# A change to a kernel

A Trainium2 kernel in raw Bass. Each change is traced through the code before it is run; then its result is given, and at the end why.

## The inputs

From the reference program:

~~~python
D_MODEL = 2048
BATCH = 1
SEQ = 512
DEPTH = 1
NSA_HEADS = 16
NSA_GROUPS = 4
NSA_HPG = NSA_HEADS // NSA_GROUPS
NSA_DIM = 64
NSA_WIDTH = NSA_HEADS * NSA_DIM
KV_WIDTH = NSA_GROUPS * NSA_DIM
N_KV_STREAMS = 6
CMP_BLOCK = 32
CMP_STRIDE = 16
CMP_HIDDEN = 256
SEL_BLOCK = 64
SEL_TOPK = 16
WINDOW = 512
QUERY_BLOCK = 128
SGU_GROUPS = 8
SGU_GROUP_DIM = 128
SGU_WIDTH = SGU_GROUPS * SGU_GROUP_DIM
SGU_CHUNK = 128
N_BRANCHES = 2
MEM_TOKENS = 256
MEM_HEADS = 4
MEM_DIM = 128
MEM_WIDTH = MEM_HEADS * MEM_DIM
FFN_HIDDEN = (8 * D_MODEL + 3 * 256 - 1) // (3 * 256) * 256
NORM_EPS = 1e-6
MASK_VALUE = -1e30
FORCED_SCORE = 1e6
IN_SPLITS = (NSA_WIDTH, N_KV_STREAMS * KV_WIDTH, NSA_HEADS * 3, SGU_WIDTH, SGU_WIDTH, N_BRANCHES * D_MODEL)
IN_WIDTH = sum(IN_SPLITS)
kernel_name = "hybrid_nsa_sgu_gated_block"
~~~

The reference program's inputs, by name, type and shape:

~~~text
x: float32 [1, 512, 2048]
mem: float32 [1, 256, 2048]
norm_mix_g: float32 [1, 2048]
w_in: float32 [1, 2048, 8752]
cmp_pe_k: float32 [1, 32, 64]
cmp_k_w1: float32 [1, 2048, 256]
cmp_k_b1: float32 [1, 256]
cmp_k_w2: float32 [1, 256, 64]
cmp_pe_v: float32 [1, 32, 64]
cmp_v_w1: float32 [1, 2048, 256]
cmp_v_b1: float32 [1, 256]
cmp_v_w2: float32 [1, 256, 64]
sgu_ln_g: float32 [1, 1024]
sgu_ln_b: float32 [1, 1024]
sgu_ws: float32 [1, 8, 128, 128]
sgu_b: float32 [1, 8, 128]
w_proj_a: float32 [1, 1024, 2048]
w_proj_b: float32 [1, 1024, 2048]
w_mix_out: float32 [1, 2048, 2048]
norm_cross_g: float32 [1, 2048]
norm_mem_g: float32 [1, 2048]
w_mq: float32 [1, 2048, 512]
w_mkv: float32 [1, 2048, 1024]
w_mo: float32 [1, 512, 2048]
norm_ffn_g: float32 [1, 2048]
w_ffn_in: float32 [1, 2048, 11264]
w_ffn_out: float32 [1, 5632, 2048]
norm_final_g: float32 [2048]
~~~

## The kernel

This version passes the check below. Parts that the changes do not touch are left out, as marked.

~~~python
import concourse.bass as bass
from concourse import mybir
from contextlib import ExitStack
F32 = mybir.dt.float32
F32R = mybir.dt.float32r
BF16 = mybir.dt.bfloat16
ACT = mybir.ActivationFunctionType
ALU = mybir.AluOpType
AX = mybir.AxisListType
P = 128
T = 512
TC = T // P
D = 2048
DK = D // P
MEM = 256
MC = MEM // P
HEADS, GROUPS, HD = 16, 4, 64
# ... lines 18 to 21 left out
SG = 8
MH = 4
# ... lines 24 to 28 left out
KIB = 1024
# ... lines 30 to 35 left out
class Phase:
    def __init__(self, prev, panels, quarters=4, groups=1, dmas=1):
# ... lines 38 to 54 left out
    def group(self, i, u):
        return self.group0 + self.ng * (2 * i + u)
    def at(self, p):
        return p // 2, p % 2
# ... lines 59 to 72 left out
    at, left, spent = [], list(range(tiles)), 0
    for step, cost in enumerate(costs):
# ... lines 75 to 84 left out
    ph, prev = {}, None
# ... lines 86 to 95 left out
def build(nc, x, mem, norm_mix_g, w_in, cmp_pe_k, cmp_k_w1, cmp_k_b1, cmp_k_w2, cmp_pe_v, cmp_v_w1,
# ... lines 97 to 99 left out
    PH = plan()
    ds = bass.ds
    with ExitStack() as ctx:
        def sem(name):
            return ctx.enter_context(nc.semaphore(name))
        base = (nc.sbuf_base + 63) // 64 * 64
        A = base + 32 * KIB
        B = A + 64 * KIB
        B2 = B + 32 * KIB
        C = B + 64 * KIB
        K = C + 40 * KIB
        def at(name, shape, dt, offset):
            return nc.alloc_sbuf_tensor_at(name, shape, dt, offset=offset)
# ... lines 113 to 115 left out
        act_hi = at("act_hi", [P, DK, T], F32R, A)
        act_lo = at("act_lo", [P, DK, T], F32R, A + 32 * KIB)
        x_rows = at("x_rows", [P, TC, D], F32, B)
        junk = at("junk", [P, D], F32, B2)
        small_rows = at("small_rows", [116, P], F32, C)
        kv_src = at("kv_src", [P, 2, GROUPS, T], F32, B2)
        blocks = [at(f"blocks_{s}", [P, 16, GROUPS, NCMP], F32, B2 + (16 + 8 * s) * KIB) for s in range(2)]
        w1 = [at(f"w1_{s}", [P, 16, CMP_HID], F32, B + 16 * KIB * s) for s in range(2)]
        hid_t = [at(f"hid_t_{s}", [P, 2, GROUPS * NCMP], F32, C + (16 + s) * KIB) for s in range(2)]
        vt = at("vt", [P, 2, T], F32, B2)
        gate_t = at("gate_t", [48, T], F32, B2 + 4 * KIB)
        q_t = at("q_t", [P, 8, T], F32, C)
        v_kv = at("v_kv", [P, 2, TC, 256], F32, C + 16 * KIB)
        k_t = at("k_t", [HD, 2, GROUPS, T], F32, C + 24 * KIB)
        qs = at("qs", [HD, HPG, T], F32, B)
# ... lines 131 to 133 left out
        o_parts = at("o_parts", [P, 2, 2, 3, HD], F32, B + 24 * KIB)
# ... lines 135 to 137 left out
        ws_rows = at("ws_rows", [P, SG, P], F32, B)
# ... lines 139 to 147 left out
        ws_t = at("ws_t", [P, SG, P], F32, C + 32 * KIB)
        rows_bc = at("rows_bc", [P, 2, 3, P], F32, C + 36 * KIB)
        gate_in = at("gate_in", [P, 2, 2, T], F32, C)
# ... lines 151 to 153 left out
        mem_rows = at("mem_rows", [P, MC, D], F32, C + 20 * KIB)
        x_cols = at("x_cols", [P, 2, TC, P], F32, C + 36 * KIB)
        mem_cols = at("mem_cols", [P, 2, MC, P], F32, C + 8 * KIB)
        xt = at("xt", [P, DK, T], F32, B)
        sq = at("sq", [P, 2, T], F32, C)
        sumsq = at("sumsq", [P, T], F32, C + 4 * KIB)
        rms_bc = at("rms_bc", [P, T], F32, C + 6 * KIB)
# ... lines 161 to 176 left out
        gated = at("gated", [P, T], F32, C + 32 * KIB)
# ... lines 178 to 183 left out
        spot = [K]
        def const(name, shape, dt=F32):
            size = mybir.dt.size(dt)
            for n in shape[1:]:
                size *= n
            t = at(name, shape, dt, spot[0])
            spot[0] += (size + 31) // 32 * 32
            return t
        ident = const("ident", [P, P])
# ... lines 193 to 196 left out
        valid = const("valid", [P, 1])
        eps = const("eps", [P, 1])
        cols = const("cols", [P, 116])
        ss = const("ss", [P, TC])
        rstd = const("rstd", [P, TC])
        bn = const("bn", [P, TC, 2, 6])
        mv_stat = const("mv_stat", [P, TC, 2])
        ln_rstd = const("ln_rstd", [P, TC])
        ln_shift = const("ln_shift", [P, TC])
        gates = const("gates", [P, TC, 48])
        kc_t = const("kc_t", [HD, GROUPS * NCMP])
        vc = const("vc", [NCMP, GROUPS, HD])
        vcg = const("vcg", [NCMP, HD])
        w2 = const("w2", [P, 2, 2, HD])
# ... lines 211 to 216 stand in the diff
        merge_dram = nc.dram_tensor("merge_gates", [2 * DK * P, T], F32, kind="Internal").ap()
        raw_landed = [sem("raw_landed0"), sem("raw_landed1")]
# ... lines 219 to 221 left out
        banks_read = sem("banks_read")
# ... lines 223 to 239 left out
        ws_masked = sem("ws_masked")
        ws_turned = sem("ws_turned")
        ws_ready = sem("ws_ready")
# ... lines 243 to 257 left out
        kv_turned = sem("kv_turned")
        kv_rows_done = sem("kv_rows_done")
# ... lines 260 to 271 left out
        gates_open = sem("gates_open")
# ... lines 273 to 286 left out
        gates_landed = [sem("gates_landed0"), sem("gates_landed1")]
# ... lines 288 to 291 left out
        mem_landed = sem("mem_landed")
# ... lines 293 to 304 left out
        norm_inv = sem("norm_inv")
        xg_done = sem("xg_done")
        xg_hi = sem("xg_hi")
        xg_lo = sem("xg_lo")
        mvt_turned = sem("mvt_turned")
        mv_ready = sem("mv_ready")
# ... lines 311 to 317 left out
        m_pv = sem("m_pv")
        mo_hi_done = sem("mo_hi_done")
# ... lines 320 to 326 stand in the diff
        y_done = sem("y_done")
        y_turned = sem("y_turned")
# ... lines 329 to 331 left out
        def wait(eng, s, value):
            if not isinstance(value, int) or value > 0:
                eng.wait_ge(s, value)
        def runs(eng, n, body, peel=False):
            if peel:
                body(0)
            if n - peel > 0:
                with eng.Fori(1 if peel else 0, n) as i:
                    body(i)
# ... lines 341 to 346 left out
        GATE_TILES = 8 * DK
        HEAD_START = 3 * 3 * T
# ... lines 349 to 356 stand in the diff
        wo_v = w_mix_out[0].rearrange("(k p) n -> p k n", p=P)
        mq_v = w_mq[0].rearrange("(k p) n -> p k n", p=P)
# ... lines 359 to 365 left out
        def _(sp):
            def panel(ph, i, u, parts):
                s = ph.slot(u)
                wait(sp, split_done, ph.quarter(i, u) - ph.nq)
                for k0, k1, src in parts:
                    sp.dma_start(raw[:, s, k0:k1, 0:src.shape[2]], src).then_inc(raw_landed[s], 16)
# ... lines 372 to 376 left out
            for c in range(0, TC, 2):
                sp.dma_start(x_rows[:, c], x_v[:, c]).then_inc(x_landed[c], 16)
            columns(PH["c"], w_in_v, C_KV, peel=True)
            sp.wait_ge(turned, DK)
            for s, w in enumerate((cmp_k_w1, cmp_v_w1)):
                sp.dma_start(w1[s][:], w[0].rearrange("(k p) n -> p k n", p=P)).then_inc(w1_landed, 16)
# ... lines 383 to 389 left out
            ph = PH["ab"]
            def ab(i):
# ... lines 392 to 405 stand in the diff
                for u in range(2):
                    n = i * 2 + u
                    panel(ph, i, u, [(0, 16, wo_v[:, :, ds(n * P, P)])])
                    wait(sp, quarters_done, ph.quarter(i, u) - ph.nq)
                    sp.dma_start(x_cols[:, u], x_v[:, :, ds(n * P, P)]).then_inc(xcol_landed[u], 16)
            runs(sp, ph.n // 2, wo, peel=True)
            columns(PH["mk"], mkv_v, 0)
# ... lines 413 to 415 left out
            def mo(i):
                for u in range(2):
                    panel(ph, i, u, [(4 * j, 4 * j + 4, mo_v[:, :, ds((i * 2 + u) * 512 + j * P, P)]) for j in range(4)])
# ... lines 419 to 428 left out
            for c in range(TC):
                sp.wait_ge(y_done, c + 1)
                sp.dma_start(out_v[:, c], y_rows[:, c]).then_inc(stored, 16)
            sp.wait_ge(stored, 16 * TC)
        @block.tensor
        def _(pe):
# ... lines 435 to 446 left out
            def group(ph, i, u, hi, lo, n=T, m=P, extra=None, ready=None):
                g = ph.group(i, u)
                b = (ph.group0 + u) % 2
                wait(pe, banks_read, g - 1)
                dst = bank[b][0:m, 0:n]
                for q in range(ph.nq):
                    if extra and q == ph.nq - 1:
                        extra(dst)
                    if ready:
                        pe.wait_ge(ready[0], ready[1] + 4 * q + 4)
                    quarter(ph, i, u, q, dst, hi, lo, q == 0, q == ph.nq - 1, 4 * q, m)
# ... lines 458 to 495 left out
            for g in range(GROUPS):
                for hh in range(2):
                    mm = pe.matmul(bank[3][0:NCMP, g * HD:(g + 1) * HD], hid_t[1][:, hh, g * NCMP:(g + 1) * NCMP],
                                   w2[:, 1, hh], start=hh == 0, stop=hh == 1)
            mm.then_inc(cmp_out, 1)
            ph = PH["v"]
            pe.wait_ge(cmp_ready, 2)
            def kv_values(i):
# ... lines 504 to 517 stand in the diff
                mm = pe.transpose(bank[2][:, c * 48:(c + 1) * 48], gate_t[:, c * P:(c + 1) * P], ident[0:48, 0:48])
            mm.then_inc(kv_turned, 1)
            pe.wait_ge(gates_done, 1)
            ph = PH["merge"]
            def attention(j):
                n0 = j * ITEMS
                def gate_tiles(tiles):
                    for k in tiles:
                        p, t = divmod(k, DK)
                        if t == 0:
                            pe.wait_ge(banks_read, j * 8 + ph.group0 + p - 1)
# ... lines 529 to 533 left out
                for step in range(STEPS):
                    tiles = TILES_AT[step]
# ... lines 536 to 572 left out
                    if 0 <= step - PV_LAG < ITEMS:
# ... lines 574 to 582 left out
                        else:
                            for kj in range(qi + 1):
                                mm = pe.matmul(o, prob_t[:, t % 3, kj], v_kv[:, b - 1, kj, ds(j * HD, HD)], start=kj == 0, stop=kj == qi)
                        mm.then_inc(pv_done, 1)
                    if step >= OT_LAG and (step - OT_LAG) % 6 == 0:
                        unit = (step - OT_LAG) // 6
                        qi = unit % TC
                        pe.wait_ge(o_summed, j * UNITS + unit + 1)
                        if unit >= 2:
# ... lines 592 to 601 stand in the diff
                wait(pe, v_rows_done, n - 1)
                for c in range(TC):
                    mm = pe.transpose(bank[2 + u][:, c * P:(c + 1) * P], sv_t[:, u, c * P:(c + 1) * P], ident[:])
                mm.then_inc(v_turned, 1)
            def sgu_v(i):
                for u in range(2):
# ... lines 608 to 614 stand in the diff
            def mix(n, u):
                pe.wait_ge(vn_done, n + 1)
                wait(pe, mix_copied, n - 1)
                if isinstance(n, int) and n < 2:
                    pe.wait_ge(v_rows_done, SG)
                for c in range(TC):
                    mm = pe.matmul(bank[2 + u][:, c * P:(c + 1) * P], vn[:, u, c], ws_t[:, ds(n, 1), :],
# ... lines 622 to 632 left out
            def ab(i):
                for u in range(2):
                    for a, (h, l) in enumerate(((oa_hi, oa_lo), (ob_hi, ob_lo))):
                        wait(pe, banks_read, ph.group(i, u) + a - 1)
                        dst = bank[(ph.group0 + a) % 2][:]
# ... lines 638 to 643 left out
            def wo(i):
                for u in range(2):
# ... lines 646 to 649 left out
                    group(ph, i, u, hi16, lo16, extra=residual,
                          ready=(merge_lo_done, 0) if isinstance(i, int) and u == 0 else None)
# ... lines 652 to 654 left out
                    for c in range(MC):
                        mm = pe.transpose(bank[2 + u][:, c * P:(c + 1) * P], mem_cols[:, u, c], ident[:])
                    mm.then_inc(mem_turned, 1)
            runs(pe, ph.n // 2, wo, peel=True)
# ... lines 659 to 672 stand in the diff
                    group(ph, i, u, hm_h, hm_l, n=MEM)
                    pe.wait_ge(banks_read, ph.group(i, u) + 1)
                    wait(pe, mv_ready, i * 2 + u - 1)
                    for c in range(MC):
# ... lines 677 to 684 stand in the diff
                    h, q = divmod(step, 4)
# ... lines 686 to 691 stand in the diff
                    h, qi = divmod(t, TC)
                    if qi == 0:
# ... lines 694 to 709 stand in the diff
                    for c in range(MC):
                        mm = pe.matmul(bank[6 + h % 2][:, qi * P:(qi + 1) * P], mv_rows[:, c, h * P:(h + 1) * P],
                                       m_prob_t[:, t % 3, c], start=c == 0, stop=c == MC - 1)
                    mm.then_inc(m_pv, 1)
            pe.wait_ge(mo_lo_done, MH)
            ph = PH["mo"]
            def mo(i):
                for u in range(2):
                    for j in range(4):
# ... lines 719 to 725 stand in the diff
                for t in range(TC):
                    mm = pe.transpose(bank[2 + u][:, t * P:(t + 1) * P], x_out[:, u, t * P:(t + 1) * P], ident[:])
                mm.then_inc(y_turned, 1)
            tiles = 0
            for c, nk in enumerate(FFN_CHUNKS):
                ph = PH[f"f{c}"]
# ... lines 732 to 737 stand in the diff
                last = c == len(FFN_CHUNKS) - 1
                def fo(i):
                    for u in range(2):
                        group(ph, i, u, lambda k: ff_hi[:, k], lambda k: ff_lo[:, k],
                              ready=(ff_lo_done, tiles - nk) if isinstance(i, int) and u == 0 else None)
                        if last and not (isinstance(i, int) and i == 0 and u == 0):
                            turn_out(i * 2 + u - 1, 1 - u)
                runs(pe, ph.n // 2, fo, peel=True)
# ... lines 746 to 751 left out
        def _(dve):
            def split(ph, i, u, width=P, quarters=None):
                s = ph.slot(u)
                for q in quarters or range(ph.nq):
                    if q == 0:
                        dve.wait_ge(raw_landed[s], ph.landed(i, u))
                    n = ph.quarter(i, u) + q
                    wait(dve, quarters_done, n - ph.nq + 1)
                    src = raw[:, s, 4 * q:4 * q + 4, 0:width]
                    dve.tensor_copy(w_hi[:, q, :, 0:width], src).then_inc(hi_done, 1)
                    dve.wait_ge(hi_done, n + 1)
                    dve.tensor_tensor(w_lo[:, q, :, 0:width], src, w_hi[:, q, :, 0:width].bitcast(F32), ALU.subtract).then_inc(split_done, 1)
            def split_all(ph, start=0, peel=False):
                def body(i):
                    for u in range(2):
                        split(ph, i, u)
                if start == 0:
                    runs(dve, ph.n // 2, body, peel)
                else:
                    with dve.Fori(start, ph.n // 2) as i:
                        body(i)
# ... lines 773 to 860 left out
            dve.scalar_tensor_tensor(out=ln_shift[:], in0=mv_stat[:, :, 0], scalar=-1.0, in1=ln_rstd[:],
                                     op0=ALU.mult, op1=ALU.mult).then_inc(ln_ready, 1)
# ... lines 863 to 868 left out
            def mem_low(n, u):
                dve.wait_ge(mem_hi, n + 1)
                dve.scalar_tensor_tensor(out=hm_lo[:, ds(n, 1), :], in0=bank[2 + u][:, 0:MEM],
                                         scalar=cols[:, ds(n + G_MEM, 1)], in1=hm_hi[:, ds(n, 1), :].bitcast(F32),
                                         op0=ALU.mult, op1=ALU.subtract).then_inc(mem_lo, 1)
# ... lines 874 to 878 left out
            runs(dve, ph.n // 2, wo, peel=True)
            def inverse(n, buf):
                dve.wait_ge(norm_root, n + 1)
                dve.reciprocal(buf[:], buf[:]).then_inc(norm_inv, 1)
                dve.wait_ge(norm_inv, n + 1)
            def normed(k, done, gain):
                wait(dve, xg_hi, done + k - 1)
                wait(dve, xg_lo, done + k - 1)
                dve.scalar_tensor_tensor(out=xg[:, k % 2], in0=xt[:, k], scalar=cols[:, gain + k:gain + k + 1],
# ... lines 888 to 907 stand in the diff
                    dve.wait_ge(m_qk, t + 1)
                    wait(dve, m_exp, t - 3)
                    dve.tensor_reduce(neg_max[:, t % 4:t % 4 + 1], bank[2 + t % 2][:, 0:MEM], AX.X, ALU.max, negate=True).then_inc(m_max, 1)
                    dve.wait_ge(m_exp, t + 1)
                    dve.reciprocal(coef[:, 0, t % 3:t % 3 + 1], den[:, 0, t % 3:t % 3 + 1]).then_inc(m_inv, 1)
# ... lines 913 to 924 stand in the diff
                    dve.tensor_tensor(mo_lo[:, h], bank[6 + h % 2][:], mo_hi[:, h].bitcast(F32), ALU.subtract).then_inc(mo_lo_done, 1)
# ... lines 926 to 938 stand in the diff
            dve.wait_ge(norm_root, 3)
            dve.reciprocal(rstd[:], ss[:]).then_inc(rstd_done, 1)
# ... lines 941 to 943 left out
            for c in range(TC):
                dve.scalar_tensor_tensor(out=y_rows[:, c], in0=y_rows[:, c], scalar=rstd[:, c:c + 1], in1=final_g_bc[:],
                                         op0=ALU.mult, op1=ALU.mult).then_inc(y_done, 1)
        @block.scalar
        def _(act):
# ... lines 949 to 960 left out
            for s, w in enumerate((cmp_k_w2, cmp_v_w2)):
                act.dma_start(w2[:, s], w[0].rearrange("(k p) n -> p k n", p=P)).then_inc(sgu_landed, 16)
# ... lines 963 to 982 left out
            def cmp_streams(i):
                for u in range(2):
                    src = result(ph, i, u)
# ... lines 986 to 988 left out
                    a.then_inc(banks_read, 1)
            runs(act, ph.n // 2, cmp_streams)
            ph = PH["q"]
            def queries(i):
                for u in range(2):
                    act.activation(q_t[:, ds(i * 2 + u, 1), :], result(ph, i, u)[:], ACT.Copy, scale=HD ** -0.5).then_inc(banks_read, 1)
            runs(act, ph.n // 2, queries)
            for s in range(2):
                for hh in range(2):
                    act.wait_ge(hid_done, 2 * s + hh + 1)
                    act.activation(hid_t[s][:, hh], bank[4 + 2 * s + hh][:, 0:GROUPS * NCMP], ACT.Gelu_apprx_tanh,
                                   bias=cols[:, B1_K + 2 * s + hh:B1_K + 2 * s + hh + 1]).then_inc(hid_act, 1)
            ph = PH["k"]
            def keys(i):
                for u in range(2):
                    src = result(ph, i, u)
                    for g in range(2):
                        a = act.activation(k_t[:, ds(i, 1), 2 * u + g, :], src[g * HD:(g + 1) * HD, :], ACT.Copy)
                    a.then_inc(banks_read, 1)
            runs(act, ph.n // 2, keys)
            act.wait_ge(cmp_out, 1)
            act.activation(kc_t[:], bank[2][0:HD, 0:GROUPS * NCMP], ACT.Copy).then_inc(cmp_ready, 1)
            act.wait_ge(cmp_out, 2)
            act.activation(vc[:].rearrange("n g d -> n (g d)"), bank[3][0:NCMP, 0:GROUPS * HD], ACT.Copy).then_inc(cmp_ready, 1)
            ph = PH["v"]
            def values(i):
                for u in range(2):
                    n = i * 2 + u
# ... lines 1017 to 1027 stand in the diff
            def attention(j):
                n0 = j * ITEMS
                for pr in range(2):
                    if pr == 1:
                        act.activation(vcg[:], vc[:, ds(j, 1), :].rearrange("n a d -> n (a d)"), ACT.Copy).then_inc(staged, 1)
                    for e in range(2):
                        act.activation(qs[:, 2 * pr + e], q_t[e * HD:(e + 1) * HD, ds(j * 2 + pr, 1), :], ACT.Copy).then_inc(staged, 1)
                for step in range(STEPS):
# ... lines 1036 to 1047 left out
                    if step >= OT_LAG and (step - OT_LAG) % 6 == 0:
                        unit = (step - OT_LAG) // 6
                        act.wait_ge(o_turned, j * UNITS + unit + 1)
                        act.activation(oa_hi[:, ds(j * 2 + unit // TC, 1), unit % TC * P:(unit % TC + 1) * P],
                                       bank[6 + unit % 2][:, 6 * HD:6 * HD + P], ACT.Copy).then_inc(oa_hi_done, 1)
                    for k in (QUARTERS_AT[step - 1] if step else []) + (QUARTERS_AT[step] if step == STEPS - 1 else []):
                        if k % 4 == 3:
# ... lines 1055 to 1057 left out
                            act.activation(gate_out[:, p % 2], bank[(ph.group0 + p) % 2][:], ACT.Copy).then_inc(banks_read, 1)
                            act.wait_ge(banks_read, j * 8 + ph.group0 + p + 1)
                            act.dma_start(merge_dram[ds((j * 8 + p) * P, P), :], gate_out[:, p % 2]).then_inc(gate_stored[p % 2], 16)
# ... lines 1061 to 1069 stand in the diff
                act.activation(v_rows[:, :, ds(n * P, P)], bank[2 + u][:].rearrange("p (c f) -> p c f", c=TC), ACT.Copy).then_inc(v_rows_done, 1)
            def sgu_v(i):
                for u in range(2):
                    n = i * 2 + u
                    src = result(ph, i, u)
                    wait(act, v_turned, n - 1)
# ... lines 1076 to 1082 stand in the diff
            act.wait_ge(ln_ready, 2)
            ph = PH["su"]
            def mix_out(n, u):
                act.wait_ge(mix_done, n + 1)
                wait(act, ob_done, n)
                act.activation(mixed[:].rearrange("p c t -> p (c t)"), bank[2 + u][:], ACT.Copy).then_inc(mix_copied, 1)
                act.wait_ge(ob_done, n + 1)
                act.activation(ob_hi[:, ds(n, 1), :], ob[:], ACT.Copy).then_inc(ob_hi_done, 1)
            def rows_in(n, u):
                for r, src in enumerate((sgu_ln_g[0], sgu_ln_b[0], sgu_b[0].rearrange("g t -> (g t)"))):
                    act.dma_start(rows_bc[:, u, r], src[ds(n * P, P)].partition_broadcast(P)).then_inc(rows_landed[u], 16)
            def sgu_u(i):
                for u in range(2):
                    n = i * 2 + u
                    wait(act, vn_done, n - 1)
                    for c in range(TC):
                        a = act.activation(vz[:, u, c], v_rows[:, c, ds(n * P, P)], ACT.Identity,
                                           scale=ln_rstd[:, c:c + 1], bias=ln_shift[:, c:c + 1])
                    a.then_inc(vz_done, 1)
                    src = result(ph, i, u)
                    wait(act, ob_done, n - 1)
                    act.activation(ut[:, u], src[:], ACT.Gelu_apprx_tanh).then_inc(banks_read, 1)
# ... lines 1105 to 1110 left out
            runs(act, ph.n // 2 - 1, sgu_u, peel=True)
# ... lines 1112 to 1114 left out
            def merge_hi(n, u):
                act.wait_ge(merge_done, n + 1)
                act.activation(act_hi[:, ds(n, 1), :], merged[:, u], ACT.Copy).then_inc(merge_hi_done, 1)
# ... lines 1118 to 1128 stand in the diff
                    act.activation(pb[:, u], src[:], ACT.Copy).then_inc(banks_read, 1)
            ab(0)
            ab(1)
            act.wait_ge(mem_landed, 16)
            for c in range(MC):
                wait(act, mem_sq, c)
                act.activation(mem_junk[:], mem_rows[:, c], ACT.Square, accum_out=ss[:, c:c + 1]).then_inc(mem_sq, 1)
            act.wait_ge(mem_sq, MC)
            act.activation(rstd[:, 0:MC], ss[:, 0:MC], ACT.Sqrt, scale=1.0 / D, bias=eps[:]).then_inc(mem_rms, 1)
# ... lines 1138 to 1142 left out
            def wo(i):
                for u in range(2):
# ... lines 1145 to 1149 left out
                    src = result(ph, i, u)
                    wait(act, summed, n - 1)
                    act.activation(sq[:, u], src[:], ACT.Square).then_inc(squared, 1)
                    act.activation(xt[:, ds(n, 1), :], src[:], ACT.Copy).then_inc(banks_read, 1)
                    act.wait_ge(mem_turned, n + 1)
                    act.activation(hm_hi[:, ds(n, 1), :], bank[2 + u][:, 0:MEM], ACT.Copy, scale=cols[:, ds(n + G_MEM, 1)]).then_inc(mem_hi, 1)
            runs(act, ph.n // 2, wo, peel=True)
            def root(n, buf):
                act.wait_ge(norm_sum, n + 1)
                act.activation(buf[:], bank[4][:], ACT.Sqrt, scale=1.0 / D, bias=eps[:]).then_inc(norm_root, 1)
# ... lines 1160 to 1172 stand in the diff
                if n < 4:
                    act.activation(mk_t[:, n], src[:, 0:MEM], ACT.Copy).then_inc(banks_read, 1)
                else:
                    wait(act, mvt_turned, n - 5)
# ... lines 1177 to 1182 stand in the diff
                    h = step // 4 - 1
                    act.activation(mq_t[:, h], result(ph, h // 2, h % 2)[:], ACT.Copy, scale=P ** -0.5).then_inc(banks_read, 1)
                t = step - M_LAG
                if 0 <= t < M_ITEMS:
                    act.wait_ge(m_max, t + 1)
# ... lines 1188 to 1194 stand in the diff
                    act.activation(mo_hi[:, h], bank[6 + h % 2][:], ACT.Copy).then_inc(mo_hi_done, 1)
            def add_out(ph, i, u, g, n, tile, total):
                src = result(ph, i, u, g, g + 1 if ph.ng > 1 else None)
                wait(act, added, n - 1)
                act.activation(add_in[:, g % 2 if ph.ng > 1 else u], src[:], ACT.Copy).then_inc(banks_read, 1)
            def square(n, tile, b, buf, sq0):
# ... lines 1201 to 1206 stand in the diff
                    for j in range(4):
                        n = (i * 2 + u) * 4 + j
# ... lines 1209 to 1219 stand in the diff
                ph = PH[f"f{c}"]
                act.wait_ge(added, n_add)
# ... lines 1222 to 1228 stand in the diff
                    act.activation(ff_hi[:, ds(i, 1), :], ff[:], ACT.Copy).then_inc(ff_hi_done, 1)
                runs(act, nk, fi, peel=c == 0)
                tiles += nk
                ph = PH[f"o{c}"]
                last = c == len(FFN_CHUNKS) - 1
                def y_out(n, u):
                    act.wait_ge(y_turned, n + 1)
                    act.activation(y_rows[:, :, ds(n * P, P)], bank[2 + u][:].rearrange("p (c f) -> p c f", c=TC), ACT.Copy).then_inc(y_copied, 1)
                def fo(i):
                    for u in range(2):
                        n = i * 2 + u
                        src = result(ph, i, u)
                        wait(act, added, n_add + n - 1)
                        act.activation(add_in[:, u], src[:], ACT.Copy).then_inc(banks_read, 1)
# ... lines 1243 to 1255 left out
            act.activation(ss[:], bank[4][:, 0:TC], ACT.Sqrt, scale=1.0 / D, bias=eps[:]).then_inc(norm_root, 1)
        @block.gpsimd
        def _(pool):
# ... lines 1259 to 1275 left out
            for s in range(2):
                for g in range(GROUPS):
                    src = kv_src[:, s, g].rearrange("p (n k a) -> p a k n", k=8, a=2)[:, 0]
# ... lines 1279 to 1312 left out
            def ab(i):
                for u in range(2):
# ... lines 1315 to 1322 left out
                    pool.tensor_tensor(act_lo[:, ds(n, 1), :], merged[:, u], act_hi[:, ds(n, 1), :].bitcast(F32), ALU.subtract).then_inc(merge_lo_done, 1)
# ... lines 1324 to 1331 left out
            def split_lo(k, done):
                pool.wait_ge(xg_hi, done + k + 1)
                pool.tensor_tensor(act_lo[:, k], xg[:, k % 2], act_hi[:, k].bitcast(F32), ALU.subtract).then_inc(xg_lo, 1)
# ... lines 1335 to 1342 left out
            clear(sumsq, 2)
            ph = PH["mo"]
            def mo(i):
                for u in range(2):
                    for j in range(4):
                        n = (i * 2 + u) * 4 + j
                        pool.wait_ge(banks_read, ph.group(i, u) + j + 1)
                        pool.tensor_tensor(xt[:, ds(n, 1), :], xt[:, ds(n, 1), :], add_in[:, j % 2], ALU.add).then_inc(added, 1)
                        if not (isinstance(i, int) and n == 0):
# ... lines 1352 to 1365 stand in the diff
                    pool.tensor_tensor(ff_lo[:, ds(i, 1), :], ff[:], ff_hi[:, ds(i, 1), :].bitcast(F32), ALU.subtract).then_inc(ff_lo_done, 1)
                runs(pool, nk, fi, peel=c == 0)
                tiles += nk
                ph = PH[f"o{c}"]
                last = c == len(FFN_CHUNKS) - 1
                def fo(i):
                    for u in range(2):
                        n = i * 2 + u
                        pool.wait_ge(banks_read, ph.group(i, u) + 1)
# ... lines 1375 to 1403 left out
~~~

## The check

Each version is built for the chip and then run in the instruction-level simulator with its race detector on. The run must end, and the outputs must be finite and agree with the reference within bounds. A version can fail by a data race, a semaphore race, a deadlock, NaN or inf, wrong values, a read of memory that it has not written, or a refusal by the build. The simulator fills memory that was never written with NaN and refuses most reads of bytes that still belong to an earlier tile.

## Change 1, to the kernel above

~~~diff
--- before.py
+++ after.py
@@ -211,6 +211,7 @@
         neg_max = const("neg_max", [P, 4])
         den = const("den", [P, 2, 6])
         coef = const("coef", [P, 2, 6])
+        print("FREE", nc.sbuf_usable_end - spot[0])
         assert spot[0] <= nc.sbuf_usable_end, spot[0]
         G_MIX, G_CROSS, G_MEM, G_FFN, G_FINAL, PE_K, PE_V, B1_K, B1_V = 0, 16, 32, 48, 64, 80, 96, 112, 114
         bank = [ctx.enter_context(nc.psum_tensor(f"bank{b}", [P, T], F32)) for b in range(8)]
@@ -320,7 +321,8 @@
         mo_lo_done = sem("mo_lo_done")
         copied = sem("copied")
         added = sem("added")
-        gated_done = sem("gated_done")
+        gate_scaled = sem("gate_scaled")
+        gate_silu = sem("gate_silu")
         ff_done = sem("ff_done")
         ff_hi_done = sem("ff_hi_done")
         ff_lo_done = sem("ff_lo_done")
@@ -349,8 +351,10 @@
         TILES_AT = spread(GATE_TILES, [step_cost(items, step, T_LAG, PV_LAG) - (0 if step else HEAD_START) for step in range(STEPS)])
         QUARTERS_AT = [[k // 4 for k in tiles if k % 4 == 3] for tiles in TILES_AT]
         AHEAD = 3
-        M_ITEMS, M_LAG = MH * TC, 5
-        M_STEPS = M_ITEMS + M_LAG + 3
+        M_ITEMS, M_LAG = MH * TC, 4
+        M_T_LAG, M_PV_LAG = M_LAG + 2, M_LAG + 3
+        M_STEPS = M_ITEMS + M_PV_LAG + 1
+        NORMED_AT = (0, 0, 3, 2, 2, 2, 2, 2)
         w_in_v = w_in[0].rearrange("(k p) n -> p k n", p=P)
         wa_v = w_proj_a[0].rearrange("(k p) n -> p k n", p=P)
         wb_v = w_proj_b[0].rearrange("(k p) n -> p k n", p=P)
@@ -392,14 +396,15 @@
                 for u in range(2):
                     n = i * 2 + u
                     panel(ph, i, u, [(0, 8, wa_v[:, :, ds(n * P, P)]), (8, 16, wb_v[:, :, ds(n * P, P)])])
-                    if isinstance(i, int) and i == 0 and u == 0:
+                    if isinstance(i, int) and u == 0:
                         sp.wait_ge(ob_lo_done, SG)
                         for b in range(2):
                             sp.wait_ge(gate_stored[b], 16 * DK)
-                        sp.dma_start(mem_rows[:], mem[0].rearrange("(c p) n -> p c n", p=P)).then_inc(mem_landed, 16)
                     wait(sp, merge_done, n - 1)
                     for b in range(2):
                         sp.dma_start(gate_in[:, u, b], merge_dram[ds(n * P + b * DK * P, P), :]).then_inc(gates_landed[u], 16)
+                if isinstance(i, int):
+                    sp.dma_start(mem_rows[:], mem[0].rearrange("(c p) n -> p c n", p=P)).then_inc(mem_landed, 16)
             runs(sp, ph.n // 2, ab, peel=True)
             ph = PH["wo"]
             def wo(i):
@@ -504,14 +509,18 @@
                 for u in range(2):
                     n = i * 2 + u
                     group(ph, i, u, hi16, lo16)
-                    pe.wait_ge(banks_read, ph.group(i, u) + 1)
-                    wait(pe, kv_rows_done, n - 1)
-                    for c in range(TC):
-                        mm = pe.transpose(bank[2 + u][:, c * P:(c + 1) * P], vt[:, u, c * P:(c + 1) * P], ident[:])
-                    mm.then_inc(kv_turned, 1)
+                    if not (isinstance(i, int) and n == 0):
+                        turn_values(n - 1, 1 - u)
+            def turn_values(n, u):
+                pe.wait_ge(banks_read, PH["v"].group0 + n + 1)
+                wait(pe, kv_rows_done, n - 1)
+                for c in range(TC):
+                    mm = pe.transpose(bank[2 + u][:, c * P:(c + 1) * P], vt[:, u, c * P:(c + 1) * P], ident[:])
+                mm.then_inc(kv_turned, 1)
             runs(pe, ph.n // 2, kv_values, peel=True)
             ph = PH["g"]
             group(ph, 0, 0, hi16, lo16, m=48)
+            turn_values(3, 1)
             pe.wait_ge(banks_read, ph.groups_end())
             pe.wait_ge(kv_rows_done, 4)
             for c in range(TC):
@@ -592,10 +601,6 @@
                             pe.wait_ge(oa_lo_done, j * UNITS + unit - 1)
                         pe.transpose(bank[6 + unit % 2][:, 6 * HD:6 * HD + P], o_rows[:, unit % 2], ident[:]).then_inc(o_turned, 1)
             runs(pe, GROUPS, attention)
-            pe.wait_ge(ws_masked, 1)
-            for g in range(SG):
-                mm = pe.transpose(bank[4 + g // 4][:, (g % 4) * P:(g % 4 + 1) * P], ws_rows[:, g], ident[:])
-            mm.then_inc(ws_turned, 1)
             ph = PH["sv"]
             def turn_v(n, u):
                 pe.wait_ge(banks_read, ph.group0 + n + 1)
@@ -608,7 +613,13 @@
                     group(ph, i, u, hi16, lo16)
                     if not (isinstance(i, int) and i == 0 and u == 0):
                         turn_v(i * 2 + u - 1, 1 - u)
-            runs(pe, ph.n // 2, sgu_v, peel=True)
+            sgu_v(0)
+            pe.wait_ge(ws_masked, 1)
+            for g in range(SG):
+                mm = pe.transpose(bank[4 + g // 4][:, (g % 4) * P:(g % 4 + 1) * P], ws_rows[:, g], ident[:])
+            mm.then_inc(ws_turned, 1)
+            with pe.Fori(1, ph.n // 2) as i:
+                sgu_v(i)
             turn_v(ph.n - 1, 1)
             ph = PH["su"]
             pe.wait_ge(ws_ready, 2)
@@ -659,14 +670,16 @@
             def norm_total(src, tiles):
                 pe.wait_ge(summed, tiles)
                 pe.matmul(bank[4][:], ones[:], src[:], start=True, stop=True).then_inc(norm_sum, 1)
-            norm_total(sumsq, DK)
             pe.wait_ge(mem_lo, DK)
             hm_h, hm_l = (lambda k: hm_hi[:, k]), (lambda k: hm_lo[:, k])
             ph = PH["mk"]
             def mem_keys(i):
                 for u in range(2):
                     group(ph, i, u, hm_h, hm_l, n=MEM)
-            runs(pe, ph.n // 2, mem_keys)
+            group(ph, 0, 0, hm_h, hm_l, n=MEM)
+            norm_total(sumsq, DK)
+            group(ph, 0, 1, hm_h, hm_l, n=MEM)
+            mem_keys(1)
             ph = PH["mv"]
             def mem_values(i):
                 for u in range(2):
@@ -677,8 +690,6 @@
                         mm = pe.transpose(bank[2 + u][:, c * P:(c + 1) * P], mv_t[:, u, c * P:(c + 1) * P], ident[:])
                     mm.then_inc(mvt_turned, 1)
             runs(pe, ph.n // 2, mem_values, peel=True)
-            pe.wait_ge(xg_lo, DK)
-            pe.wait_ge(mv_ready, 4)
             ph = PH["mq"]
             for step in range(M_STEPS):
                 if step < 16:
@@ -686,6 +697,8 @@
                     i, u = ph.at(h)
                     if q == 0:
                         pe.wait_ge(banks_read, ph.group0 + h - 1)
+                    if h == 0:
+                        pe.wait_ge(xg_lo, 4 * q + 4)
                     quarter(ph, i, u, q, bank[(ph.group0 + h) % 2][:], hi16, lo16, q == 0, q == 3, 4 * q)
                 t = step - M_LAG
                 if 0 <= t < M_ITEMS:
@@ -694,16 +707,18 @@
                         pe.wait_ge(banks_read, ph.group0 + h + 1)
                     wait(pe, m_exp, t - 1)
                     pe.matmul(bank[2 + t % 2][:, 0:MEM], mq_t[:, h, qi * P:(qi + 1) * P], mk_t[:, h], start=True, stop=True).then_inc(m_qk, 1)
-                t = step - M_LAG - 1
+                t = step - M_T_LAG
                 if 0 <= t < M_ITEMS:
                     pe.wait_ge(m_norm, t + 1)
                     wait(pe, m_ptc, t - 1)
                     for c in range(MC):
                         mm = pe.transpose(bank[4 + t % 2][:, c * P:(c + 1) * P], m_prob_n[:, t % 3, c * P:(c + 1) * P], ident[:])
                     mm.then_inc(m_pt, 1)
-                t = step - M_LAG - 2
+                t = step - M_PV_LAG
                 if 0 <= t < M_ITEMS:
                     h, qi = divmod(t, TC)
+                    if t == 0:
+                        pe.wait_ge(mv_ready, 4)
                     pe.wait_ge(m_ptc, t + 1)
                     if qi == 0:
                         wait(pe, mo_lo_done, h - 1)
@@ -719,7 +734,6 @@
                         wait(pe, banks_read, ph.group(i, u) + j - 1)
                         quarter(ph, i, u, j, bank[(ph.group0 + j) % 2][:], lambda k: mo_hi[:, k], lambda k: mo_lo[:, k], True, True, 0)
             runs(pe, ph.n // 2, mo)
-            norm_total(sumsq, 2 * DK)
             def turn_out(n, u):
                 pe.wait_ge(added, n + 3 * DK + 1)
                 wait(pe, y_copied, n - 1)
@@ -732,6 +746,8 @@
                 def fi(i):
                     for u in range(2):
                         group(ph, i, u, hi16, lo16, ready=(xg_lo, DK) if c == 0 and u == 0 and isinstance(i, int) else None)
+                        if c == 0 and u == 0 and isinstance(i, int):
+                            norm_total(sumsq, 2 * DK)
                 runs(pe, ph.n // 2, fi, peel=c == 0)
                 tiles += nk
                 ph = PH[f"o{c}"]
@@ -888,20 +904,23 @@
                                          in1=rms_bc[:], op0=ALU.mult, op1=ALU.mult).then_inc(xg_done, 1)
             split(PH["mk"], 0, 0)
             mem_low(DK - 1, 1)
+            split(PH["mk"], 0, 1)
             inverse(0, rms_bc)
             k = 0
-            for n in range(1, 8):
-                for _ in range(3 if n < 3 else 2):
+            for n in range(2, 8):
+                for _ in range(NORMED_AT[n]):
                     normed(k, 0, G_CROSS)
                     k += 1
                 split(PH["mk" if n < 4 else "mv"], n % 4 // 2, n % 2)
-            assert k == DK
             quarters = [(PH["mq"], p, q) for p in range(4) for q in range(4)] + [(PH["mo"], 0, q) for q in range(4)]
             def split_next():
                 m, p, q = quarters.pop(0)
                 split(m, *m.at(p), quarters=(q,))
             for _ in range(AHEAD):
                 split_next()
+            while k < DK:
+                normed(k, 0, G_CROSS)
+                k += 1
             for step in range(M_STEPS):
                 t = step - M_LAG
                 if 0 <= t < M_ITEMS:
@@ -913,12 +932,12 @@
                     dve.wait_ge(m_inv, t + 1)
                     wait(dve, m_pt, t - 2)
                     dve.tensor_scalar(m_prob_n[:, t % 3], m_prob[:, t % 3], coef[:, 0, t % 3:t % 3 + 1], None, ALU.mult).then_inc(m_norm, 1)
-                t = step - M_LAG - 1
+                t = step - M_T_LAG
                 if 0 <= t < M_ITEMS:
                     dve.wait_ge(m_pt, t + 1)
                     wait(dve, m_pv, t - 2)
                     dve.tensor_copy(m_prob_t[:, t % 3].rearrange("p c q -> p (c q)"), bank[4 + t % 2][:, 0:MEM]).then_inc(m_ptc, 1)
-                t = step - M_LAG - 3
+                t = step - M_PV_LAG - 1
                 if t >= 0 and t % TC == TC - 1:
                     h = t // TC
                     dve.wait_ge(mo_hi_done, h + 1)
@@ -926,13 +945,26 @@
                 if quarters and step < 16 + 4 - AHEAD:
                     split_next()
             assert not quarters
+            def gained_low(n):
+                dve.wait_ge(xg_hi, DK + n + 1)
+                dve.scalar_tensor_tensor(out=act_lo[:, ds(n, 1), :], in0=xt[:, ds(n, 1), :], scalar=cols[:, ds(n + G_FFN, 1)],
+                                         in1=act_hi[:, ds(n, 1), :].bitcast(F32), op0=ALU.mult, op1=ALU.subtract).then_inc(xg_lo, 1)
             split(PH["mo"], 0, 1)
-            split_all(PH["mo"], start=1)
-            split(PH["f0"], 0, 0)
+            def mo(i):
+                for u in range(2):
+                    for q in range(4):
+                        split(PH["mo"], i, u, quarters=(q,))
+                        gained_low((i * 2 + u - 2) * 4 + q)
+            with dve.Fori(1, PH["mo"].n // 2) as i:
+                mo(i)
+            for u in range(2):
+                for q in range(4):
+                    if u == 1:
+                        gained_low(DK - 4 + q)
+                    split(PH["f0"], 0, u, quarters=(q,))
+                    if u == 0:
+                        gained_low(DK - 8 + q)
             inverse(1, rms_bc)
-            for k in range(DK):
-                normed(k, DK, G_FFN)
-            split(PH["f0"], 0, 1)
             split_all(PH["f0"], start=1)
             for name in ("o0", "f1", "o1", "f2", "o2"):
                 split_all(PH[name])
@@ -1017,11 +1049,18 @@
                     src = result(ph, i, u)
                     wait(act, kv_turned, n - 1)
                     act.activation(vt[:, u], src[:], ACT.Copy).then_inc(banks_read, 1)
-                    act.wait_ge(kv_turned, n + 1)
-                    act.activation(v_kv[:, ds(i, 1), :, u * P:(u + 1) * P], bank[2 + u][:].rearrange("p (c f) -> p c f", c=TC), ACT.Copy).then_inc(kv_rows_done, 1)
+                    if u == 1:
+                        value_rows(n - 1, i, 0)
+                    elif not (isinstance(i, int) and n == 0):
+                        value_rows(n - 1, i - 1, 1)
+            def value_rows(n, i, u):
+                act.wait_ge(kv_turned, n + 1)
+                dst = v_kv[:, i] if isinstance(i, int) else v_kv[:, ds(i, 1)].rearrange("p a c f -> p (a c) f")
+                act.activation(dst[:, :, u * P:(u + 1) * P], bank[2 + u][:].rearrange("p (c f) -> p c f", c=TC), ACT.Copy).then_inc(kv_rows_done, 1)
             runs(act, ph.n // 2, values, peel=True)
             ph = PH["g"]
             act.activation(gate_t[:], result(ph, 0, 0)[0:48, :], ACT.Copy).then_inc(banks_read, 1)
+            value_rows(3, 1, 1)
             act.wait_ge(kv_turned, 5)
             act.activation(gates[:].rearrange("p c g -> p (c g)"), bank[2][:, 0:TC * 48], ACT.Sigmoid).then_inc(gates_done, 1)
             ph = PH["merge"]
@@ -1061,9 +1100,6 @@
             runs(act, GROUPS, attention, peel=True)
             act.wait_ge(oa_lo_done, GROUPS * UNITS)
             act.dma_start(ws_rows[:], sgu_ws[0].rearrange("g t s -> t g s")).then_inc(ws_landed, 16)
-            act.wait_ge(ws_turned, 1)
-            for h in range(2):
-                act.activation(ws_t[:, 4 * h:4 * h + 4].rearrange("p g t -> p (g t)"), bank[4 + h][:], ACT.Copy).then_inc(ws_ready, 1)
             ph = PH["sv"]
             def v_out(n, u):
                 act.wait_ge(v_turned, n + 1)
@@ -1076,7 +1112,12 @@
                     act.activation(sv_t[:, u], src[:], ACT.Gelu_apprx_tanh).then_inc(banks_read, 1)
                     if not (isinstance(i, int) and n == 0):
                         v_out(n - 1, 1 - u)
-            runs(act, ph.n // 2, sgu_v, peel=True)
+            sgu_v(0)
+            act.wait_ge(ws_turned, 1)
+            for h in range(2):
+                act.activation(ws_t[:, 4 * h:4 * h + 4].rearrange("p g t -> p (g t)"), bank[4 + h][:], ACT.Copy).then_inc(ws_ready, 1)
+            with act.Fori(1, ph.n // 2) as i:
+                sgu_v(i)
             v_out(ph.n - 1, 1)
             act.wait_ge(ln_stats, 3 * TC)
             act.activation(ln_shift[:], mv_stat[:, :, 1], ACT.Sqrt, bias=eps[:]).then_inc(ln_sqrt, 1)
@@ -1118,11 +1159,11 @@
             def ab(i):
                 for u in range(2):
                     n = i * 2 + u
-                    act.wait_ge(gates_landed[u], i * 32 + 32)
-                    act.activation(gate_in[:, u], gate_in[:, u], ACT.Sigmoid).then_inc(gates_open, 1)
                     src = result(ph, i, u, 0, 2)
                     wait(act, merge_done, n - 1)
                     act.activation(pa[:, u], src[:], ACT.Copy).then_inc(banks_read, 1)
+                    act.wait_ge(gates_landed[u], i * 32 + 32)
+                    act.activation(gate_in[:, u], gate_in[:, u], ACT.Sigmoid).then_inc(gates_open, 1)
                     if not (isinstance(i, int) and n == 0):
                         merge_hi(n - 1, 1 - u)
                     src = result(ph, i, u, 1, 4)
@@ -1160,13 +1201,13 @@
             def split_hi(k, done):
                 act.wait_ge(xg_done, done + k + 1)
                 act.activation(act_hi[:, k], xg[:, k % 2], ACT.Copy).then_inc(xg_hi, 1)
-            root(0, rms_bc)
             k = 0
             for n in range(8):
-                if n > 0:
-                    for _ in range(3 if n < 3 else 2):
-                        split_hi(k, 0)
-                        k += 1
+                if n == 1:
+                    root(0, rms_bc)
+                for _ in range(NORMED_AT[n]):
+                    split_hi(k, 0)
+                    k += 1
                 ph = PH["mk" if n < 4 else "mv"]
                 i, u = n % 4 // 2, n % 2
                 src = result(ph, i, u)
@@ -1177,6 +1218,9 @@
                     act.activation(mv_t[:, u], src[:, 0:MEM], ACT.Copy).then_inc(banks_read, 1)
                     act.wait_ge(mvt_turned, n - 3)
                     act.activation(mv_rows[:, :, (n - 4) * P:(n - 3) * P], bank[2 + u][:, 0:MEM].rearrange("p (c f) -> p c f", c=MC), ACT.Copy).then_inc(mv_ready, 1)
+            while k < DK:
+                split_hi(k, 0)
+                k += 1
             ph = PH["mq"]
             for step in range(M_STEPS + 1):
                 if step in (4, 8, 12, 16):
@@ -1188,7 +1232,7 @@
                     wait(act, m_norm, t - 2)
                     act.activation(m_prob[:, t % 3], bank[2 + t % 2][:, 0:MEM], ACT.Exp, bias=neg_max[:, t % 4:t % 4 + 1],
                                    accum_out=den[:, 0, t % 3:t % 3 + 1]).then_inc(m_exp, 1)
-                t = step - M_LAG - 3
+                t = step - M_PV_LAG - 1
                 if t >= 0 and t % TC == TC - 1:
                     h = t // TC
                     act.wait_ge(m_pv, TC * (h + 1))
@@ -1201,6 +1245,8 @@
                 act.wait_ge(added, n + 1)
                 wait(act, summed, sq0 - 1)
                 act.activation(buf, xt[:, ds(tile, 1), :], ACT.Square).then_inc(squared, 1)
+            def gained_high(n):
+                act.activation(act_hi[:, ds(n, 1), :], xt[:, ds(n, 1), :], ACT.Copy, scale=cols[:, ds(n + G_FFN, 1)]).then_inc(xg_hi, 1)
             ph = PH["mo"]
             def mo(i):
                 for u in range(2):
@@ -1209,11 +1255,11 @@
                         add_out(ph, i, u, j, n, n, DK)
                         if not (isinstance(i, int) and n == 0):
                             square(n - 1, n - 1, 1 - j % 2, sq[:, 1 - j % 2], DK + n - 1)
+                            gained_high(n - 1)
             runs(act, ph.n // 2, mo, peel=True)
             square(DK - 1, DK - 1, 1, sq[:, 1], 2 * DK - 1)
+            gained_high(DK - 1)
             root(1, rms_bc)
-            for k in range(DK):
-                split_hi(k, DK)
             tiles = 0
             n_add = DK
             for c, nk in enumerate(FFN_CHUNKS):
@@ -1222,7 +1268,9 @@
                 def fi(i):
                     src = result(ph, i, 0)
                     wait(act, ff_done, tiles + i)
-                    act.activation(gated[:], src[:], ACT.Silu).then_inc(banks_read, 1)
+                    act.activation(gated[:], src[:], ACT.Copy).then_inc(banks_read, 1)
+                    act.wait_ge(gate_scaled, 2 * (tiles + i) + 1)
+                    act.activation(gated[:], gated[:], ACT.Silu).then_inc(gate_silu, 1)
                     src = result(ph, i, 1)
                     act.activation(up[:], src[:], ACT.Copy).then_inc(banks_read, 1)
                     act.wait_ge(ff_done, tiles + i + 1)
@@ -1352,14 +1400,18 @@
                             total(sumsq, sq[:, 1 - j % 2], n - 1 + DK)
             runs(pool, ph.n // 2, mo, peel=True)
             total(sumsq, sq[:, 1], 2 * DK - 1)
-            for k in range(DK):
-                split_lo(k, DK)
             clear(sumsq_f, 3)
+            pool.wait_ge(norm_inv, 2)
             tiles = 0
             for c, nk in enumerate(FFN_CHUNKS):
                 ph = PH[f"f{c}"]
                 def fi(i):
+                    pool.wait_ge(banks_read, ph.group(i, 0) + 1)
+                    pool.tensor_tensor(gated[:], gated[:], rms_bc[:], ALU.mult).then_inc(gate_scaled, 1)
+                    pool.wait_ge(gate_silu, tiles + i + 1)
+                    pool.tensor_tensor(gated[:], gated[:], rms_bc[:], ALU.mult).then_inc(gate_scaled, 1)
                     pool.wait_ge(banks_read, ph.group(i, 1) + 1)
+                    pool.wait_ge(gate_scaled, 2 * (tiles + i) + 2)
                     wait(pool, ff_lo_done, i + tiles)
                     pool.tensor_tensor(ff[:], gated[:], up[:], ALU.mult).then_inc(ff_done, 1)
                     pool.wait_ge(ff_hi_done, i + tiles + 1)
~~~

### Trace

1. The diff in order.
 - A print, and `gated_done` becomes `gate_scaled` and `gate_silu`. The lags are M_LAG 4, M_T_LAG 6, M_PV_LAG 7, with NORMED_AT added.
 - The `mem_rows` load moves to the end of `ab(0)`.
 - Value transposes (banks 2/3, `vt`, `v_kv`) trail by one tile on PE and ACT.
 - The `ws_rows` transposes (banks 4/5) and the `ws_t` copies follow `sgu_v(0)`.
 - `norm_total` moves after the first mk group, and the second one after the first f0 group.
 - The mq loop waits on `xg_lo` by quarter, with `mv_ready` at the first pv.
 - DVE and ACT spread the normed tiles. During mo and just after it, `gained_high` and `gained_low` fill `act_hi`/`act_lo` without rms.
 - In `ab`, ACT copies `pa` before the sigmoid.
 - FFN: ACT copies `gated`, Pool multiplies by `rms_bc`, ACT applies Silu, Pool multiplies by `rms_bc` again, then forms `ff`.

2. `mem_rows` covers C+20..C+36 KiB and crosses `ws_t` at C+32. Its load still follows `sp.wait_ge(ob_lo_done, SG)`. ACT runs `ab(0)` and `ab(1)` before waiting on `mem_landed`, and of `merge_done` SP needs only 0 before that DMA. No cycle. In `ab`, `pa` still follows `merge_done` n-1 and the sigmoid still follows `gates_landed`.

3. Value tiles. PE issues group 0, group 1, turn 0, group 2, turn 1, group 3, turn 2, the g group, turn 3. ACT copies vt 0, vt 1, rows 0, vt 2, rows 1, vt 3, rows 2, gate_t, rows 3. ACT at vt 2 waits for `kv_turned` 1, issued after group 1. The g group needs only the first three value copies. Turn 3 needs `kv_rows_done` 2. The gate transposes wait for `kv_rows_done` 4 before bank 2 is reused. `gate_t` at B2+4 KiB lies past the 4 KiB `vt`. Order and buffers hold.

4. The ws transposes. Could banks 4/5 meet sv? sv uses banks 0/1 and 2/3. Both engines run `sgu_v(0)` first, and its group and `turn_v` do not depend on ws. PE still waits for `ws_ready` 2 before su. The addresses of `sv_t` and `v_rows` beside `ws_rows` (B..B+4 KiB) are left out, so no fault is shown here.

5. Mk and normed. PE: group 0, total, group 1. ACT: copy 0, root, copy 1. DVE: split 0, `mem_low`, split 1, `inverse`. PE waits for `mem_lo` DK, which DVE issues before split 1. NORMED_AT sums to 13 and both trailing loops add 13, 14, 15. The rms chain closes.

6. Mq loop. DVE pops 3 quarters ahead and 17 in the steps, 20 in all, so the assertion holds. Item t=0: qk at step 4, transpose at step 6, pv at step 7. ACT copies mq head 0 at step 4, before exp 0. Transpose t waits for `m_ptc` t-1, so its bank was emptied of item t-2. m_prob_n[t%3] is rewritten after `m_pt` t-2, which covers item t-3. The last, t=15: pv at step 22, `mo_hi` at step 23, inside 24 steps. Could qk 0 overwrite bank 2 while ACT still reads mv? It waits for a `banks_read` that ACT posts after all mv copies. The Trainium skill calls ScalarE's queue strict FIFO, so that closes.

7. Gained tiles. `gained_high(n)` follows `square(n)`'s wait on `added`. `gained_low(n)` waits for `xg_hi` DK+n+1. In the Fori at i=1 DVE covers tiles 0..7, then 8..11 beside f0 panel 0, then 12..15 before the quarters of f0 panel 1. Split (f0,0,1,q=2) needs PE quarter 2 of panel 0, which needs `xg_lo` DK+12; 15 are posted. q=3 needs DK+16, also posted. PE then issues `norm_total`, ACT roots, and DVE inverts after split (0,1). No deadlock. `xg_lo` takes Pool's 16 before DVE's, since PE waited for 16 at mq.

8. FFN mathematics. Silu(r·h1)·r·h2 equals the old result, and the scalars and SBUF operands are legal for ACT and Pool. `gated` is rewritten at tile i after `ff_done` tiles+i, and each handover carries a wait. Closed for `gated`.

9. The new reads of `rms_bc` last through all of f0, f1 and f2. Formerly its last reader was the `normed` loop before FFN. Its place stays `rms_bc = at("rms_bc", [P, T], F32, C + 6 * KIB)`, C+6..C+8. Does FFN data land there? The `ff_hi`/`ff_lo` placement lines are left out, but sizes constrain them. FFN_HIDDEN is 22·256 = 5632, so 44 tiles; names o0, f1, o1, f2, o2 give three chunks, so some chunk holds at least 15 tiles. A 4-byte tile is 2 KiB per partition, so each of the two buffers takes at least 30 KiB.

10. Free places during FFN. The 32 KiB below A matches raw (16 KiB) and w_hi, w_lo (8 KiB each). A holds act_hi and act_lo, 64 KiB, read by every chunk. B..B2 holds xt, 32 KiB. Past K = base+200 KiB lie constants, with under 8 KiB of the 208 KiB usable that the Trainium skill gives for SBUF. What remains is B2..K, 72 KiB. In offsets from B2, rms_bc is 38..40 and `gated` (C+32) is 64..66. The gaps are 0..38, 40..64 and 66..72. Only one 30 KiB buffer fits; the other must cover rms_bc, if both are 4 bytes wide. `ff_hi[...].bitcast(F32)` shows that for hi, and lo goes through the same group path as F32R `act_lo`.

11. How it shows. With hi at B2 and lo at C, which fits `gated` at C+32, tile 3 of `ff_lo` is exactly C+6..C+8. Pool writes it with `then_inc(ff_lo_done, 1)` at tile 3. At tile 4 Pool waits only for `banks_read`, then multiplies `gated` by `rms_bc`. That `banks_read` comes from ACT after `ff_done` 4, which precedes `ff_lo` tile 3. The wait on `ff_lo_done` comes only later, before `ff`. So nothing orders the write before the read. The code elsewhere places waits even between Pool's own accesses: `wait(pool, ff_lo_done, i + tiles)` guards `ff` against Pool's own earlier read. The Trainium skill's GPSIMD page likewise says that consecutive Pool instructions are not a barrier between cores.

12. If instead `ff_hi` covers C+6, ACT's write is ordered through `ff_hi_done` before the next read, and the result is wrong values: the scale becomes FFN activations.

13. `clear(sumsq_f, 3)` now runs before `norm_total` has read `sumsq`. Its body and the buffer's address are left out; no fault is shown.

14. Weighing: the lags, transposes and gained tiles hold. The extended life of `rms_bc` collides with a FFN buffer by size. The likelier layout meets an unordered Pool write and read at f0 tile 4, before any output can be compared; the other layout gives wrong values. The forecast is a data race, with wrong values second.

Verdict before the run: it fails with a data race (chance of passing: 13 in 100).

### Result

The version read memory that it had not written, or went out of bounds.

~~~text
RuntimeError: Attempt to read data for sbuf tensor rms_bc_99 (id: 56) accessed memory that's potentially conflicting with
  - ff_lo_115 (line 112, 
~~~

## Trying a fix

Steps 9 to 11 found it: `rms_bc_99` (id 56) at C+6 KiB lies under `ff_lo_115`; the message is cut after "line 112". The scale needs 2 KiB unused throughout FFN; the dead `kc_t`, `vc`, `vcg`, `w2` constants give that without growing `spot`.

~~~diff
--- before.py
+++ after.py
@@ -158,5 +158,4 @@
         sq = at("sq", [P, 2, T], F32, C)
         sumsq = at("sumsq", [P, T], F32, C + 4 * KIB)
-        rms_bc = at("rms_bc", [P, T], F32, C + 6 * KIB)
         xg = at("xg", [P, 2, T], F32, C + 8 * KIB)
         hm_hi = at("hm_hi", [P, DK, MEM], F32R, B2)
@@ -205,4 +204,5 @@
         ln_shift = const("ln_shift", [P, TC])
         gates = const("gates", [P, TC, 48])
+        rms_bc = at("rms_bc", [P, T], F32, spot[0])
         kc_t = const("kc_t", [HD, GROUPS * NCMP])
         vc = const("vc", [NCMP, GROUPS, HD])
~~~

The 2048 bytes from `kc_t` end inside `w2`, before `neg_max`, and no FFN buffer reaches them. Attention has finished with these constants before `root(0, rms_bc)` writes there, since PE issues `norm_total` after it and ACT waits for `norm_sum`. The space total is unchanged. The remaining risk is a left-out late reader of a constant, or a second fault in FFN or its final norm that the stopped run hid. Passing is likely. Chance of passing: 84 in 100.

The patched version passed the check.

The run confirms that the patch cures the fault: the scale no longer shares bytes with `ff_lo`. It was not run on a chip. No part of the change is given up, and the new place also serves `root(0, rms_bc)`. That `kc_t`, `vc`, `vcg` and `w2` are dead by then rests partly on left-out lines, as do the value of `NCMP` in their sizes and the places of the FFN buffers; the run met no conflict there. The printed code shows no other place to mend.

## Why change 1 failed

The rule comes from the check: most reads of bytes that another tensor has taken are refused. What protected the lines before the change was the end of the buffer's life: the second-norm `normed` loop was its last printed reader, ahead of the FFN writes.

A chip would be harmed: with shared bytes, later FFN tiles would be scaled by split residuals instead of the inverse rms. Not run on a chip.

The trace in hindsight. Steps 9 to 11 reached the cause. The miss is the class: step 11 says "So nothing orders the write before the read" and step 14 ranks a race first. The check lists a refused read of bytes of an earlier tile, and the overlap, ordered or not, meets that rule once `ff_lo` is written. A wait between the two would have mended nothing, since the scale would still be overwritten. Step 12 repeats the slip: an ordered overlap was forecast as wrong values, although the same refusal covers it. The patched version passes with new bytes for the scale and no added wait.

Step 11 also leans on the GPSIMD warning. That page speaks of partitions which a different core wrote; here both operands start at partition 0 and span 128, so each core reads only the 16 partitions that it wrote itself, and the warning's case is a different one.

Step 10's gaps exclude `gated` but not `up` and `ff`, whose places are not printed; its conclusion agrees with the message.

To carry over. When a change lets a buffer at a fixed address be read in a later phase, compare its bytes with every buffer that is written between its own last write and that read; with an overlap most such reads are refused as another tensor's data, and a wait that orders the two mends nothing.
